# A change to a kernel

A Trainium2 kernel in Tile. Each change is traced through the code before it is run; then its result is given, and at the end why.

## The inputs

From the reference program:

~~~python
D_MODEL = 1024
BATCH = 1
SEQ = 512
DEPTH = 2
HEAD_DIM = 64
N_DIFF_HEADS = 6
DIFF_QK_DIM = HEAD_DIM // 2
N_GQA_HEADS = 6
N_GQA_KV_HEADS = 2
GQA_GROUP = N_GQA_HEADS // N_GQA_KV_HEADS
N_MEM_HEADS = 4
N_MEM = 256
GRID_W = 64
Q_BLOCK = 128
ROPE_THETA = 10000.0
NORM_EPS = 1e-6
DIFF_W = N_DIFF_HEADS * HEAD_DIM
GQA_W = N_GQA_HEADS * HEAD_DIM
GQA_KV_W = N_GQA_KV_HEADS * HEAD_DIM
MEM_W = N_MEM_HEADS * HEAD_DIM
D_MIX = DIFF_W + GQA_W + MEM_W
IN_SIZES = [DIFF_W, DIFF_W, DIFF_W, DIFF_W, GQA_W, GQA_KV_W, GQA_KV_W, GQA_W, MEM_W, MEM_W]
D_IN = sum(IN_SIZES)
IN_OFFSETS = [int(v) for v in np.cumsum(IN_SIZES)[:-1]]
N_MIXERS = 4
D_FF = 2816
EPS = 1e-6
S5_GROUP = 16
S5_GROUPS = D_MODEL // S5_GROUP
S5_STATE = 64
DT_MIN = 1e-3
DT_MAX = 1e-1
CONV_W = 31
GM_CHUNK = 128
GM_E = 2 * D_MODEL
GM_HEADS = 8
AT_HEADS = D_MODEL // HEAD_DIM
PATTERNS = ((128, 1), (512, 4), (2048, 16))
N_PATTERNS = len(PATTERNS)
BLOCK = 128
NUM_BUCKETS = 32
MAX_DISTANCE = 2048
def setup_inputs(seed=0):
    out = dict(first_inputs(seed))
    for name, value in second_inputs(seed + 1).items():
        if name != "x":
            out[name + "_2"] = value
    return out
def setup_inputs(seed=0):
    import zlib
    import numpy as np
    out = dict(_drawn_inputs(seed))
    spreads = {}
    factors = {'gqa_q_norm': 8.0,
     'gqa_k_norm': 8.0,
     'mem_norm': 8.0,
     's5_a_re_2': 200.0,
     's5_b_glu_2': 24.809,
     'cv_b_in_2': 8.0,
     'cv_dw_b_2': 6.848,
     'cv_ln_b_2': 8.0,
     'cv_b_out_2': 7.793,
     'diff_lambda': 4.411,
     'diff_subln': 8.0,
     's5_a_im_2': 38.928,
     's5_log_dt_2': 41.472,
     's5_b_re_2': 54.216,
     's5_b_im_2': 53.84,
     's5_c_re_2': 53.992,
     's5_c_im_2': 53.744}
    for name, (base, spread) in spreads.items():
        noise = np.random.default_rng([zlib.crc32(name.encode()), seed]).standard_normal(out[name].shape)
        drawn = base * np.exp(spread * noise) if base else spread * noise
        out[name] = __import__('jax').numpy.asarray(drawn.astype(out[name].dtype))
    for name, factor in factors.items():
        out[name] = (out[name] * factor).astype(out[name].dtype)
    return out
~~~

## The kernel

This version passes the check below. Parts that the changes do not touch are left out, as marked.

~~~python
import math
from contextlib import ExitStack
import concourse.bass as bass
import concourse.tile as tile
from concourse import mybir
from concourse.masks import make_identity
F32 = mybir.dt.float32
F32R = mybir.dt.float32r
I32 = mybir.dt.int32
AF = mybir.ActivationFunctionType
ALU = mybir.AluOpType
AX = mybir.AxisListType
P = 128
D = 1024
T = 4
# ... lines 16 to 54 left out
class Kern:
    def __init__(self, ctx, tc, aps):
        self.tc, self.nc, self.a = tc, tc.nc, aps
        nc = self.nc
        self.pool = ctx.enter_context(tc.tile_pool(name="sb", bufs=1))
        self.psp = ctx.enter_context(tc.tile_pool(name="ps", bufs=1, space=bass.MemoryType.PSUM))
        self.dram = ctx.enter_context(tc.tile_pool(name="dr", bufs=1, space=bass.MemoryType.DRAM))
        self.cnt = 0
        self.ident = self.sb([P, P], F32, "ident", 1)
# ... lines 64 to 74 left out
    def sb(self, shape, dt, tag, bufs):
        return self.pool.tile(shape, dt, tag=tag, bufs=bufs, name=self.name())
    def u4(self, shape, dt=F32):
        return self.sb(shape, dt, "u4", 10)
    def u8(self, shape, dt=F32):
        return self.sb(shape, dt, "u8", 6)
    def s2(self, shape, dt=F32):
        return self.sb(shape, dt, "s2", 5)
    def st(self, n):
        return self.sb([P, n], F32, "st", 24)
    def ps(self, tag, shape=None):
        bufs = {"big": 2, "pj": 1, "av": 1, "tp": 2}[tag]
        shape = shape or ([P, 2, 512] if tag == "big" else [P, 512])
        return self.psp.tile(shape, F32, tag=tag, bufs=bufs, name=self.name())
    def pjav(self):
        self.flip ^= 1
        return self.ps("pj" if self.flip else "av")
    def act(self, k):
        return (self.act0 if k < 4 else self.act1)[:, k % 4]
# ... lines 94 to 96 left out
        for k0, nk in _groups(kt, n):
            c = nk * n
            o = off + P * k0 * n
            raw = self.sb([P, 1024], F32, "raw", 2)
# ... lines 101 to 112 left out
    def splith(self, h, l, src):
        nc = self.nc
        nc.scalar.activation(h, src, AF.Copy)
        nc.vector.tensor_tensor(out=l, in0=src, in1=h.bitcast(F32), op=ALU.subtract)
# ... lines 117 to 133 left out
    def prenorm(self, xt, g, dest, t):
        nc = self.nc
        xn = self.u4([P, D])
        ss = self.st(1)
        nc.scalar.activation(xn, xt, AF.Square, accum_out=ss)
# ... lines 139 to 143 left out
    def to_parts(self, src, dst):
        nc = self.nc
        tp = self.ps("tp", [P, 4, P])
# ... lines 147 to 153 left out
    def chain(self, t, y0, ss0, ps1, gpost, mul, nxt, bias=None):
# ... lines 155 to 158 left out
        src = ps1
        if bias is not None:
            src = t1
            nc.vector.tensor_tensor(out=t1, in0=ps1, in1=bias[:, 512:1024], op=ALU.add)
        nc.scalar.activation(junk, src, AF.Square, accum_out=ss1)
# ... lines 164 to 172 left out
    def half0(self, ps, gpost, bias=None):
        nc = self.nc
        y0 = self.s2([P, 512])
        ss0 = self.st(1)
        src = ps
        if bias is not None:
            nc.vector.tensor_tensor(out=y0, in0=ps, in1=bias[:, 0:512], op=ALU.add)
            src = y0
        junk = y0 if bias is None else self.u4([P, 512])
        nc.scalar.activation(junk, src, AF.Square, accum_out=ss0)
        nc.vector.tensor_tensor(out=y0, in0=src, in1=gpost[:, 0:512], op=ALU.mult)
        return y0, ss0
    def gpost_tile(self, row):
        g = self.sb([P, D], F32, "gb", 1)
        self.nc.sync.dma_start(out=g, in_=self.a["gv"][row:row + 1, :].partition_broadcast(P))
        return g
    def out_proj(self, key0, key1, lhs, gpost, mul, nxt, bias=None):
        ws = list(self.load(key0))
        ys = []
        for t in range(T):
            ps = self.pjav()
            for k in range(8):
                self.mm3(ps, lhs(k, t), ws[k], k == 0, k == 7)
            ys.append(self.half0(ps, gpost, bias))
        ws = list(self.load(key1))
        for t in range(T):
            ps = self.pjav()
            for k in range(8):
                self.mm3(ps, lhs(k, t), ws[k], k == 0, k == 7)
            self.chain(t, *ys[t], ps, gpost, mul, nxt, bias)
    def ffn(self, i, s, nxt, hook=None):
        nc = self.nc
        gts = []
# ... lines 206 to 212 stand in the diff
                    pair = self.u8([P, 2, 2, 512], F32R)
                gt = pair[:, f % 2]
            sg = self.s2([P, 512])
            gg = self.s2([P, 512])
            nc.scalar.activation(sg, ps[:, 0], AF.Silu)
            nc.vector.tensor_tensor(out=gg, in0=sg, in1=ps[:, 1], op=ALU.mult)
            self.splith(gt[:, 0], gt[:, 1], gg)
            gts.append(gt)
        for f0 in range(0, NF, 2):
            if f0 == 0:
                ws = [list(self.load(("U", i, s, f))) for f in (0, 1)]
                pss = [self.ps("big") for f in (0, 1)]
                for hf in range(2):
                    c = slice(hf * 256, hf * 256 + 256)
# ... lines 227 to 233 left out
                if hook:
                    hook(0)
            else:
                for f in (f0, f0 + 1):
                    ws = list(self.load(("U", i, s, f)))
                    ps = self.ps("big")
# ... lines 240 to 244 left out
                    if hook:
                        hook(f - 1)
# ... lines 247 to 249 left out
        bg = [self.ps("big"), self.ps("big")]
# ... lines 251 to 255 left out
        b2 = self.ps("big")
        acc = [self.ps("pj"), self.ps("av"), b2[:, 0], b2[:, 1]]
# ... lines 258 to 268 left out
    def attn(self, l, nxt):
# ... lines 270 to 272 left out
        par = self.sb([P, 792], F32, "par", 1)
# ... lines 274 to 279 left out
        S = {}
# ... lines 281 to 297 left out
        def turn(st, lo, n, dst, t):
            tp = self.ps("tp", [P, 4, P])
# ... lines 300 to 302 left out
        def half_split(h, lo, src):
            act.activation(h, src, AF.Copy, scale=0.5)
            v.scalar_tensor_tensor(out=lo, in0=src, scalar=0.5, in1=h.bitcast(F32), op0=ALU.mult, op1=ALU.subtract)
# ... lines 306 to 310 left out
        def chunk_d(ci):
            qT = self.u8([P, 4, 512], F32R)
            kT = self.u8([P, 4, 512], F32R)
            vS = self.u4([P, T, 2, P], F32R)
            S["D", ci] = qT, kT, vS
            ws = list(self.load(("D", l, ci)))
            late = None
            for t in range(T):
                ps = self.ps("pj")
                yield from proj(ps[:, 0:384], self.atok(t), ws)
                ab = self.s2([P, 2, 256])
                for cs in range(2):
                    for qk in range(2):
                        o = 32 * cs + 16 * qk
                        v.tensor_tensor(
                            out=ab[:, cs, qk * P:qk * P + P].rearrange("p (g f) -> p g f", f=16),
                            in0=ps[:, qk * P:qk * P + P].rearrange("p (g f) -> p g f", f=16),
                            in1=rt[:, t, o:o + 16].unsqueeze(1).to_broadcast([P, 8, 16]), op=ALU.mult)
                self.splith(vS[:, t, :, 0:64], vS[:, t, :, 64:128], ps[:, 256:384].rearrange("p (h e) -> p h e", h=2))
                rq = self.s2([P, 8, 32])
                roped(ab.rearrange("p c (g h f) -> p c g h f", h=2, f=16), rq.rearrange("p g (h f) -> p g h f", h=2))
                yield
                if late:
                    late()
                st = self.u4([P, 8, P], F32R)
                for qk in range(2):
# ... lines 337 to 343 left out
                    self.splith(h, lo, s.unsqueeze(2).to_broadcast([P, 4, 2, 32]))
                def late(st=st, t=t):
                    turn(st, 0, 4, qT, t)
                    turn(st, 4, 4, kT, t)
            yield
            late()
            yield
        def chunk_g(ci):
            qT = self.u8([P, 3, 512], F32R)
            kT = self.u4([P, 2, 512], F32R)
            vS = self.s2([P, T, P], F32R)
            S["G", ci] = qT, kT, vS
            gcs = S["gcs"]
            ws = list(self.load(("G", l, ci)))
            late = None
            for t in range(T):
                ps = self.ps("pj")
# ... lines 361 to 372 stand in the diff
                v.tensor_tensor(out=xn, in0=q4, in1=r.unsqueeze(2).to_broadcast([P, 4, 64]), op=ALU.mult)
                ab = self.s2([P, 2, 4, 64])
                for cs in range(2):
                    v.tensor_tensor(out=ab[:, cs, 0:3], in0=xn[:, 0:3], in1=gcs[:, t, cs, 0].unsqueeze(1).to_broadcast([P, 3, 64]), op=ALU.mult)
                    v.tensor_tensor(out=ab[:, cs, 3], in0=xn[:, 3], in1=gcs[:, t, cs, 1], op=ALU.mult)
                rq = sq
                roped(ab.rearrange("p c h (a x f) -> p c (h a) x f", a=2, x=2), rq.rearrange("p h (a x f) -> p (h a) x f", a=2, x=2))
                yield
                st = self.u4([P, 5, P], F32R)
                self.splith(st[:, 0:3, 0:64], st[:, 0:3, 64:128], rq[:, 0:3])
                self.splith(st[:, 3].rearrange("p (c e) -> p c e", c=2), st[:, 4].rearrange("p (c e) -> p c e", c=2),
                            rq[:, 3].unsqueeze(1).to_broadcast([P, 2, 64]))
                def late(st=st, t=t):
                    turn(st, 0, 3, qT, t)
                    turn(st, 3, 2, kT, t)
            yield
            late()
            yield
        def chunk_mem():
            memT = [self.u8([P, 4, 2, 256], F32R) for _ in range(2)]
            gn = self.gain(4 + l)
            for m in range(2):
                mt = self.u4([P, D])
                nc.sync.dma_start(out=mt, in_=self.a["mem"][:, m * D:(m + 1) * D])
                self.prenorm(mt, gn, lambda k0: memT[k0 // 4][:, :, :, m * P:(m + 1) * P], m)
                yield
            kT = self.u8([P, 4, 2, 256], F32R)
            vS = self.u4([P, 2, 4, P], F32R)
            ws = list(self.load(("MKV", l)))
            for m in range(2):
                ps = self.ps("pj")
                yield from proj(ps, [[memT[k // 4][:, k % 4, p, m * P:(m + 1) * P] for p in range(2)] for k in range(8)], ws)
                st = self.u4([P, 4, 2, P], F32R)
                kv = ps[:, 0:256].rearrange("p (h e) -> p h e", h=4).unsqueeze(2).to_broadcast([P, 4, 2, 64])
                self.splith(st[:, :, 0].rearrange("p h (c e) -> p h c e", c=2), st[:, :, 1].rearrange("p h (c e) -> p h c e", c=2), kv)
                half_split(vS[:, m, :, 0:64], vS[:, m, :, 64:128], ps[:, 256:512].rearrange("p (h e) -> p h e", h=4))
                yield
# ... lines 410 to 416 left out
            for t in range(T):
                ps = self.ps("pj")
                yield from proj(ps[:, 0:256], self.atok(t), ws)
                st = self.s2([P, 4, P], F32R)
                q4 = ps[:, 0:256].rearrange("p (h e) -> p h e", h=4)
# ... lines 422 to 428 left out
                ps = self.ps("pj")
# ... lines 430 to 448 left out
        def unit_scores(u):
            kind, ci, hd, t0 = u["id"]
            if kind == "D":
                qT, kT, _ = S["D", ci]
                sc = self.ps("big")
# ... lines 454 to 456 left out
            elif kind == "G":
                qT, kT, _ = S["G", ci]
                sc = self.ps("big")
# ... lines 460 to 466 left out
            else:
                qT, kT, _ = S["M"]
                sc = self.ps("big", [P, T, 256])
# ... lines 470 to 483 left out
        def unit_turn(u):
# ... lines 485 to 487 left out
            if kind == "M":
                for q in range(2):
                    tp = self.ps("tp", [P, 2, 2, P])
# ... lines 491 to 500 left out
            for i in range(1 if kind == "D" else 2):
                c = slice((t0 + i) * P, (t0 + i + 1) * P)
                tp = self.ps("tp", [P, T, P])
# ... lines 504 to 510 left out
        def unit_av(u):
# ... lines 512 to 514 left out
            vS = S["M"][2] if kind == "M" else S[kind, ci][2]
            head = kind, ci, hd
            if head not in S:
                S[head] = self.ps("av")
            acc = S[head]
            nk = 2 if kind == "M" else T
            for hf in ((0, 1) if kind == "M" else (t0 // 2,)):
                c = slice(hf * 256, hf * 256 + 256)
                for kt in range(nk):
                    vs = {"D": lambda: vS[:, kt, hd], "G": lambda: vS[:, kt], "M": lambda: vS[:, kt, hd]}[kind]()
                    kp = kt + 2 * (hd % 2) if kind == "M" else kt
# ... lines 526 to 528 left out
        def unit_out(u):
# ... lines 530 to 535 left out
            o = self.ps("tp", [P, T, 64])
# ... lines 537 to 548 left out
            act.activation(os[:, 0], o, AF.Copy)
# ... lines 550 to 557 left out
            g.tensor_tensor(out=mh, in0=os[:, 0], in1=q.unsqueeze(2).to_broadcast([P, T, 64]), op=ALU.mult)
            g.tensor_tensor(out=mh, in0=mh, in1=sub.unsqueeze(1).to_broadcast([P, T, 64]), op=ALU.mult)
        for _ in chunk_d(0):
            pass
        tables()
        S["mix"] = self.sb([P, T, D], F32, "x", 1)
        pth = self.u8([P, T, 512], F32R)
        ptl = self.u8([P, T, 512], F32R)
        units = [dict(id=("D", ci, hd, t)) for ci in range(3) for hd in range(2) for t in range(T)]
        units += [dict(id=("G", ci, hd, t)) for ci in range(2) for hd in range(3) for t in (0, 2)]
        units += [dict(id=("M", 0, hd, 0)) for hd in range(4)]
        n = len(units)
        fill = [(8, chunk_d(1)), (16, chunk_d(2)), (24, chunk_g(0)), (30, chunk_g(1)), (36, chunk_mem()), (n + 6, chunk_gate(0))]
        def step(i):
            nonlocal fill
            k = 2
            while fill and k > 0:
                try:
                    next(fill[0][1])
# ... lines 577 to 579 left out
        def need(i):
            while fill and i < n and fill[0][0] <= i:
                for _ in fill[0][1]:
                    pass
                fill.pop(0)
        unit_scores(units[0])
        unit_scores(units[1])
        exps(units[0])
# ... lines 588 to 593 stand in the diff
            if 0 <= i - 1 < n:
                unit_low(units[i - 1])
            first = i < n and units[i]["id"][0] == "M" and units[i]["id"][2] == 0
            if first:
                unit_av(units[i - 1])
# ... lines 599 to 606 left out
        for _, f in fill:
            for _ in f:
                pass
        for _ in chunk_gate(1):
            pass
        self.x = self.sb([P, T, D], F32, "x", 1)
# ... lines 613 to 615 left out
    def round_(self, out, x, mul):
        m = 12582912.0
        self.nc.vector.tensor_scalar(out=out, in0=x, scalar1=mul, scalar2=m, op0=ALU.mult, op1=ALU.add)
        self.nc.vector.tensor_scalar(out=out, in0=out, scalar1=m, scalar2=None, op0=ALU.subtract)
    def stt(self, out, a, s, b, op0, op1):
        self.nc.vector.scalar_tensor_tensor(out=out, in0=a, scalar=s, in1=b, op0=op0, op1=op1)
    def small(self, n):
        return self.sb([P, n], F32, f"sm{n}", 10)
    def exp_(self, out, x, n):
        nc = self.nc
        v = nc.vector
        y, k, p, a, b = (self.small(n) for _ in range(5))
# ... lines 628 to 631 left out
        cs = [1.0 / 5040, 1.0 / 720, 1.0 / 120, 1.0 / 24, 1.0 / 6, 0.5, 1.0]
# ... lines 633 to 639 left out
        for src, dst in ((a, i), (b, j)):
# ... lines 641 to 644 left out
    def sincos(self, cos, sin, y, n):
# ... lines 646 to 649 left out
        rest = math.pi / 2 - c1
# ... lines 651 to 654 left out
        src = y
        for cc in (c1, c2, c3, c4):
            self.stt(r, q, -cc, src, ALU.mult, ALU.add)
            src = r
        v.tensor_tensor(out=z, in0=r, in1=r, op=ALU.mult)
        v.tensor_scalar(out=s, in0=z, scalar1=-1.9515295891e-4, scalar2=None, op0=ALU.mult)
        for cc in (8.3321608736e-3, -1.6666654611e-1):
# ... lines 662 to 665 left out
        for cc in (-1.388731625493765e-3, 4.166664568298827e-2, -0.5):
            self.stt(c, c, cc, z, ALU.add, ALU.mult)
        v.tensor_scalar(out=c, in0=c, scalar1=1.0, scalar2=None, op0=ALU.add)
        m, mm, od, ev = (self.small(n) for _ in range(4))
# ... lines 670 to 682 left out
        v.tensor_tensor(out=cos, in0=cos, in1=z, op=ALU.subtract)
    def lambdas(self):
        nc = self.nc
        lp = self.s2([P, 2, 4, 32])
        nc.sync.dma_start(out=lp, in_=self.a["lamp"].partition_broadcast(P))
        pr = self.s2([P, 2, 2, 32])
        for j in range(2):
            nc.vector.tensor_tensor(out=pr[:, :, j], in0=lp[:, :, 2 * j], in1=lp[:, :, 2 * j + 1], op=ALU.mult)
        s = self.sb([P, 4], F32, "lam", 1)
        nc.vector.tensor_reduce(out=s, in_=pr.rearrange("p l j e -> p (l j) e"), axis=AX.X, op=ALU.add)
        self.exp_(s, s, 4)
        self.neglam = self.sb([P, 2], F32, "nlam", 1)
        for l in range(2):
            lam0 = 0.8 - 0.6 * math.exp(-0.3 * l)
            nc.vector.tensor_tensor(out=self.neglam[:, l:l + 1], in0=s[:, 2 * l + 1:2 * l + 2], in1=s[:, 2 * l:2 * l + 1], op=ALU.subtract)
            nc.vector.tensor_scalar(out=self.neglam[:, l:l + 1], in0=self.neglam[:, l:l + 1], scalar1=lam0, scalar2=None, op0=ALU.subtract)
    def cmul(self, cr, ci, ar, ai, br, bi, n):
# ... lines 700 to 703 left out
        z, w = self.small(n), self.small(n)
        v.tensor_tensor(out=z, in0=ar, in1=bi, op=ALU.mult)
        v.tensor_tensor(out=w, in0=ai, in1=br, op=ALU.mult)
        v.tensor_tensor(out=cr, in0=x, in1=y, op=ALU.subtract)
# ... lines 708 to 716 stand in the diff
        ar, ai, ld = pr[:, 0], pr[:, 1], pr[:, 2]
# ... lines 718 to 736 stand in the diff
        v.reciprocal(out=den, in_=den)
        v.tensor_scalar(out=nr, in0=pw[:, 0, 0], scalar1=1.0, scalar2=None, op0=ALU.subtract)
        v.tensor_tensor(out=fr, in0=nr, in1=ar, op=ALU.mult)
        v.tensor_tensor(out=x, in0=pw[:, 0, 1], in1=ai, op=ALU.mult)
        v.tensor_tensor(out=fr, in0=fr, in1=x, op=ALU.add)
        v.tensor_tensor(out=f[:, 0], in0=fr, in1=den, op=ALU.mult)
        v.tensor_tensor(out=fi, in0=pw[:, 0, 1], in1=ar, op=ALU.mult)
        v.tensor_tensor(out=x, in0=nr, in1=ai, op=ALU.mult)
        v.tensor_tensor(out=fi, in0=fi, in1=x, op=ALU.subtract)
        v.tensor_tensor(out=f[:, 1], in0=fi, in1=den, op=ALU.mult)
        for a, b, c in ((0, 0, 1), (1, 0, 2), (1, 1, 3)):
            self.cmul(pw[:, c, 0], pw[:, c, 1], pw[:, a, 0], pw[:, a, 1], pw[:, b, 0], pw[:, b, 1], 32)
        v.tensor_tensor(out=self.mag, in0=self.mag, in1=self.mag, op=ALU.mult)
        v.tensor_tensor(out=self.mag, in0=self.mag, in1=self.mag, op=ALU.mult)
        self.cmul(u[:, 1, 0], u[:, 1, 1], u[:, 0, 0], u[:, 0, 1], u[:, 0, 0], u[:, 0, 1], 32)
        src = u[:, 1]
        for m in range(7):
            self.cmul(uc[:, m, 0], uc[:, m, 1], src[:, 0], src[:, 1], src[:, 0], src[:, 1], 32)
            src = uc[:, m]
        self.uc = uc
        bb = self.u8([P, 2, 32, 32])
        nc.sync.dma_start(out=bb, in_=self.a["s5b"])
        cc = self.u8([P, 2, 32, 32])
        nc.sync.dma_start(out=cc, in_=self.a["s5c"])
        for hf in range(2):
            js = slice(16 * hf, 16 * hf + 16)
            mt = self.u8([P, 2, 2, 16, 32])
            for m in range(2):
                for ri in range(2):
# ... lines 766 to 783 stand in the diff
                    v.tensor_tensor(out=mt[:, m, ri], in0=bb[:, ri, js], in1=pws(2 - t, m), op=ALU.mult)
            v.tensor_tensor(out=wt[:, 0, :, t], in0=mt[:, 0, 0], in1=mt[:, 1, 1], op=ALU.subtract)
# ... lines 786 to 910 stand in the diff
            z2 = self.u8([P, 2, 2, 512], F32R)
            for ff in range(2):
                f = 2 * f2 + ff
                ps = self.pjav()
# ... lines 915 to 917 left out
                sg, gf = self.s2([P, 512]), self.s2([P, 512])
                nc.scalar.activation(sg, ps, AF.Sigmoid, bias=bgl[:, f:f + 1])
                af = self.act(f)
                g.tensor_tensor(out=gf, in0=af[:, 0].bitcast(F32), in1=af[:, 1].bitcast(F32), op=ALU.add)
                v.tensor_tensor(out=gf, in0=gf, in1=sg, op=ALU.mult)
                self.splith(z2[:, ff, 0], z2[:, ff, 1], gf)
            zt.append(z2)
# ... lines 925 to 927 left out
    def conv(self, nxt):
        nc, v, g = self.nc, self.nc.vector, self.nc.gpsimd
        par = self.sb([P, 792], F32, "par", 1)
        cp = par[:, 0:288].rearrange("p (f e) -> p f e", f=8)
        nc.sync.dma_start(out=cp, in_=self.a["cvp"])
        wh = self.sb([P, 8, 31], F32R, "cvh", 1)
        wl = par[:, 288:536].rearrange("p (f e) -> p f e", f=8)
        v.tensor_copy(wh, cp[:, :, 5:36])
        v.tensor_tensor(out=wl, in0=cp[:, :, 5:36], in1=wh.bitcast(F32), op=ALU.subtract)
        ones = self.sb([P, P], F32, "ones", 1)
# ... lines 938 to 940 left out
        cs = []
        for f in range(8):
            ws = list(self.load(("CI", f)))
            ps = self.ps("big")
            halves = [slice(0, 256), slice(256, 512)] if f == 0 else [slice(0, 512)]
# ... lines 946 to 963 left out
            pc = self.ps("pj")
# ... lines 965 to 975 left out
            if mean is None:
                mean = self.ps("av")
            nc.tensor.matmul(mean, ones, a, start=(f == 0), stop=(f == 7))
        var = self.ps("pj")
        for f in range(8):
            v.scalar_tensor_tensor(out=cs[f], in0=mean, scalar=-1.0 / D, in1=cs[f], op0=ALU.mult, op1=ALU.add)
            sq = self.s2([P, 512])
            nc.scalar.activation(sq, cs[f], AF.Square)
            nc.tensor.matmul(var, ones, sq, start=(f == 0), stop=(f == 7))
        vd = self.s2([P, T, P])
        v.tensor_tensor(out=vd, in0=var.rearrange("p (t c) -> p t c", t=T), in1=self.ident.unsqueeze(1).to_broadcast([P, T, P]), op=ALU.mult)
# ... lines 987 to 990 left out
        v.tensor_tensor(out=vd, in0=self.ident.unsqueeze(1).to_broadcast([P, T, P]), in1=vc.unsqueeze(2).to_broadcast([P, T, P]), op=ALU.mult)
        rs = self.ps("pj")
        nc.tensor.matmul(rs, ones, vd.rearrange("p t c -> p (t c)"), start=True, stop=True)
        for f in range(8):
            v.tensor_tensor(out=cs[f], in0=cs[f], in1=rs, op=ALU.mult)
            s = self.s2([P, 512])
            nc.scalar.activation(s, cs[f], AF.Silu, scale=cp[:, f, 3:4], bias=cp[:, f, 4:5])
            af = self.act(f).rearrange("p r (t c) -> p r t c", t=T)
            self.splith(af[:, 0], af[:, 1], s.rearrange("p (c t) -> p t c", t=T))
# ... lines 1000 to 1002 left out
    def run(self, out, phases):
        nc = self.nc
        rows = {"a0": 0, "a1": 1, "f00": 6, "s5": 7, "f01": 8, "f10": 9, "cv": 10, "f11": 11}
        self.xsave = self.dram.tile([P, T, D], F32, name="xsave")
        xin = self.a["x"].rearrange("p (t d) -> p t d", t=T)
        self.x = self.sb([P, T, D], F32, "x", 1)
# ... lines 1009 to 1011 left out
        for t in range(T):
            self.prenorm(self.x[:, t], g, self.act_dest(t), t)
        self.xsrc = xin
        if "a0" in phases or "a1" in phases:
# ... lines 1016 to 1024 stand in the diff
            state = {}
            def nxt(t, last=last, following=following, state=state):
                if last:
                    nc.sync.dma_start(out=out[:, t * D:(t + 1) * D], in_=self.x[:, t])
# ... lines 1029 to 1032 left out
                    nc.sync.dma_start(out=self.xsave[:, t], in_=self.x[:, t])
                self.prenorm(self.x[:, t], state["g"], self.act_dest(t), t)
            if ph[0] == "a":
                self.attn(int(ph[1]), nxt)
                self.xsrc = self.xsave
# ... lines 1038 to 1049 stand in the diff
            else:
                self.conv(nxt)
def block_kernel(tc, W, x, mem, gv, hg, lamp, rope, s5p, s5d, s5b, s5c, s5g, cvp, out, phases=ALL):
    aps = dict(W=W, x=x, mem=mem, gv=gv, hg=hg, lamp=lamp, rope=rope, s5p=s5p, s5d=s5d, s5b=s5b, s5c=s5c, s5g=s5g, cvp=cvp)
    with ExitStack() as ctx:
        Kern(ctx, tc, aps).run(out, phases)
def _layout(np, a):
    from numpy import ascontiguousarray as cont
    W = np.empty(WSIZE, np.float32)
    def put(key, w):
        kt, n, off = PLAN[key]
        v = w.reshape(kt, P, n).transpose(1, 0, 2)
        for k0, nk in _groups(kt, n):
            o = off + P * k0 * n
            W[o:o + P * nk * n] = v[:, k0:k0 + nk].reshape(-1)
    for l in range(2):
        w = a["w_in"][l]
        dq, dk, dv, dg, gq, gk, gvv, gg, mq, mg = np.split(w, np.cumsum([384, 384, 384, 384, 384, 128, 128, 384, 256])[:9], axis=1)
        for i in range(3):
            c = slice(128 * i, 128 * i + 128)
# ... lines 1070 to 1079 left out
    for i in range(2):
        for s in range(2):
            w1, w3, w2 = a["ffn_w1_2"][i, s], a["ffn_w3_2"][i, s], a["ffn_w2_2"][i, s]
            for f in range(NF):
                c = slice(P * f, P * f + P)
# ... lines 1085 to 1112 left out
    cc, cs = tables(pos % 64, 32)
    q = 32.0 ** -0.5
    rope = np.concatenate([lc * q, lc, ls * q, ls, rc, cc, rs, cs], 1).astype(np.float32)
# ... lines 1116 to 1120 left out
    r["s5d"] = cont(a["s5_d_2"][0].reshape(2, 32, 16).transpose(0, 2, 1).reshape(32, 32))
# ... lines 1122 to 1136 left out
_ORDER = ["W", "x", "mem", "gv", "hg", "lamp", "rope", "s5p", "s5d", "s5b", "s5c", "s5g", "cvp"]
def kernel(**inputs):
# ... lines 1139 to 1141 left out
    arrays = _layout(_np, {k: _np.asarray(v) for k, v in inputs.items()})
    nc = _bacc.Bacc("TRN2", target_bir_lowering=False, num_devices=1)
    args, given = [], {}
    for name in _ORDER:
        v = arrays[name]
# ... lines 1147 to 1153 stand in the diff
~~~

## The check

Each version is built for the chip and then run in the instruction-level simulator with its race detector on. The run must end, and the outputs must be finite and agree with the reference within bounds. A version can fail by a data race, a semaphore race, a deadlock, NaN or inf, wrong values, a read of memory that it has not written, or a refusal by the build. The simulator fills memory that was never written with NaN and refuses most reads of bytes that still belong to an earlier tile. Tile gives a tile its slot at its first write; tiles of one tag take their slots in the order in which the code first writes them, while other ready work may be reordered; a deadlock over slots is found when the kernel is built.

## Change 1, to the kernel above

~~~diff
--- before.py
+++ after.py
@@ -206,7 +206,7 @@
         pair = None
         def gate(f, ps):
             nonlocal pair
-            if f < 10:
+            if f not in (4, 5) and f < 12:
                 gt = self.u4([P, 2, 512], F32R)
             else:
                 if f % 2 == 0:
@@ -361,12 +361,13 @@
                 yield from proj(ps[:, 0:320], self.atok(t), ws)
                 sq = self.s2([P, 4, 64])
                 xn = self.s2([P, 4, 64])
-                q4 = ps[:, 0:256].rearrange("p (h e) -> p h e", h=4)
-                act.activation(sq, q4, AF.Square)
+                q4 = xn
+                act.activation(xn, ps[:, 0:256].rearrange("p (h e) -> p h e", h=4), AF.Copy)
+                half_split(vS[:, t, 0:64], vS[:, t, 64:128], ps[:, 256:320])
+                g.tensor_tensor(out=sq, in0=xn, in1=xn, op=ALU.mult)
                 ss = self.st(4)
                 v.tensor_reduce(out=ss, in_=sq, axis=AX.X, op=ALU.add)
                 r = self.rsq(ss, 4, 64 * EPS, 8.0)
-                half_split(vS[:, t, 0:64], vS[:, t, 64:128], ps[:, 256:320])
                 yield
                 if late:
                     late()
@@ -588,6 +589,7 @@
         for i in range(n + 2):
             if i + 2 < n:
                 need(i + 2)
+            if i + 2 < n:
                 unit_scores(units[i + 2])
             if i + 1 < n:
                 exps(units[i + 1])
@@ -708,9 +710,10 @@
         v.tensor_tensor(out=ci, in0=z, in1=w, op=ALU.add)
     def s5_params(self):
         nc, v = self.nc, self.nc.vector
-        self.mats = self.dram.tile([4, P, 8, 1024], F32, name="mats")
-        prm = self.u4([P, 1024])
-        pr = prm[:, 0:96].rearrange("p (a j) -> p a j", a=3)
+        self.mats = self.dram.tile([8, P, 2, 4, 512], F32, name="mats")
+        prm = self.sb([P, 792], F32, "par", 1)
+        tmp = self.s2([P, 512])
+        pr = tmp[:, 0:96].rearrange("p (a j) -> p a j", a=3)
         nc.sync.dma_start(out=pr, in_=self.a["s5p"])
         self.s5d = self.sb([P, 32], F32, "s5d", 1)
         nc.sync.dma_start(out=self.s5d[96:128], in_=self.a["s5d"])
@@ -718,19 +721,19 @@
         dt, mag, t0 = self.small(32), self.small(32), self.small(32)
         self.exp_(dt, ld, 32)
         v.tensor_tensor(out=t0, in0=dt, in1=ar, op=ALU.mult)
-        self.mag = prm[:, 992:1024]
+        self.mag = self.sb([P, 32], F32, "mag", 1)
         self.exp_(self.mag, t0, 32)
-        uc = prm[:, 96:544].rearrange("p (m a j) -> p m a j", m=7, a=2)
+        uc = prm[:, 0:448].rearrange("p (m a j) -> p m a j", m=7, a=2)
         ang = self.small(32)
         v.tensor_tensor(out=ang, in0=dt, in1=ai, op=ALU.mult)
-        u = prm[:, 544:672].rearrange("p (m a j) -> p m a j", m=2, a=2)
+        u = tmp[:, 96:224].rearrange("p (m a j) -> p m a j", m=2, a=2)
         self.sincos(u[:, 0, 0], u[:, 0, 1], ang, 32)
-        self.pw = prm[:, 672:928].rearrange("p (m a j) -> p m a j", m=4, a=2)
+        self.pw = prm[:, 448:704].rearrange("p (m a j) -> p m a j", m=4, a=2)
         pw = self.pw
         for j in range(2):
             v.tensor_tensor(out=pw[:, 0, j], in0=self.mag, in1=u[:, 0, j], op=ALU.mult)
         den, nr, fr, fi, x = (self.small(32) for _ in range(5))
-        f = prm[:, 928:992].rearrange("p (a j) -> p a j", a=2)
+        f = prm[:, 704:768].rearrange("p (a j) -> p a j", a=2)
         v.tensor_tensor(out=den, in0=ar, in1=ar, op=ALU.mult)
         v.tensor_tensor(out=x, in0=ai, in1=ai, op=ALU.mult)
         v.tensor_tensor(out=den, in0=den, in1=x, op=ALU.add)
@@ -766,18 +769,18 @@
                     v.tensor_tensor(out=mt[:, m, ri], in0=bb[:, ri, js], in1=f[:, m, js].unsqueeze(2).to_broadcast([P, 16, 32]), op=ALU.mult)
             v.tensor_tensor(out=bb[:, 0, js], in0=mt[:, 0, 0], in1=mt[:, 1, 1], op=ALU.subtract)
             v.tensor_tensor(out=bb[:, 1, js], in0=mt[:, 0, 1], in1=mt[:, 1, 0], op=ALU.add)
-        nci = self.u4([P, 32, 32])
+        nci = self.sb([P, 32, 32], F32, "gb", 1)
         nc.gpsimd.tensor_scalar(out=nci, in0=cc[:, 1], scalar1=-1.0, scalar2=None, op0=ALU.mult)
         self.bb, self.cc, self.nci = bb, cc, nci
     def s5_batch(self, b):
         nc, v, g = self.nc, self.nc.vector, self.nc.gpsimd
-        js = slice(8 * b, 8 * b + 8)
+        js = slice(4 * b, 4 * b + 4)
         bb, cc, nci, pw = self.bb, self.cc, self.nci, self.pw
         def pws(k, m):
-            return pw[:, k, m, js].unsqueeze(2).to_broadcast([P, 8, 32])
-        wt = self.u8([P, 2, 8, T, 32])
-        wo = self.u8([P, 2, 8, T, 32])
-        mt = self.u8([P, 2, 2, 8, 32])
+            return pw[:, k, m, js].unsqueeze(2).to_broadcast([P, 4, 32])
+        wt = self.u4([P, 2, 4, T, 32])
+        td = self.u8([P, 4, 512])
+        mt = self.s2([P, 2, 2, 4, 32])
         for t in range(3):
             for m in range(2):
                 for ri in range(2):
@@ -786,125 +789,154 @@
             v.tensor_tensor(out=wt[:, 1, :, t], in0=mt[:, 0, 1], in1=mt[:, 1, 0], op=ALU.add)
         for ri in range(2):
             v.tensor_copy(wt[:, ri, :, 3], bb[:, ri, js])
-        kp = self.ps("av", [P, 8, 32])
-        for j in range(8):
-            nc.tensor.matmul(kp[:, j], wt[:, 0, j].rearrange("p t h -> p (t h)"), cc[:, 0, 8 * b + j], start=True, stop=False)
-            nc.tensor.matmul(kp[:, j], wt[:, 1, j].rearrange("p t h -> p (t h)"), nci[:, 8 * b + j], start=False, stop=True)
-        td = self.u8([P, 2, 1024])
-        tt = td[:, 0].rearrange("p (j t h) -> p j t h", j=8, t=T)
-        k0 = self.s2([P, 8, 32])
-        g.tensor_tensor(out=k0[96:128], in0=self.ident[96:128, 96:128].unsqueeze(1).to_broadcast([32, 8, 32]),
-                        in1=self.s5d[96:128, js].unsqueeze(2).to_broadcast([32, 8, 32]), op=ALU.mult)
-        v.tensor_tensor(out=k0[96:128], in0=k0[96:128], in1=kp[96:128], op=ALU.add)
+        k0 = self.s2([P, 4, 32])
+        g.tensor_tensor(out=k0[96:128], in0=self.ident[96:128, 96:128].unsqueeze(1).to_broadcast([32, 4, 32]),
+                        in1=self.s5d[96:128, js].unsqueeze(2).to_broadcast([32, 4, 32]), op=ALU.mult)
         g.memset(td[:, 0], 0.0)
-        for t2 in range(T):
-            for t in range(t2 + 1):
-                s = t + 3 - t2
-                src = k0[96:128] if s == 3 else kp[32 * s:32 * s + 32]
-                nc.scalar.activation(tt[32 * t:32 * t + 32, :, t2], src, AF.Copy)
-        d0 = td[:, 1].rearrange("p (j c) -> p j c", j=8)
-        g.tensor_copy(d0, self.mag[:, js].unsqueeze(2).to_broadcast([P, 8, P]))
+        d0 = td[:, 1].rearrange("p (j c) -> p j c", j=4)
+        g.tensor_copy(d0, self.mag[:, js].unsqueeze(2).to_broadcast([P, 4, P]))
         g.memset(d0[:, :, 0], 0.0)
-        nc.sync.dma_start(out=self.mats[b, :, 6:8], in_=td)
+        wo = td[:, 2:4].rearrange("p r (j t h) -> p r j t h", j=4, t=T)
         for t in range(T):
             for m in range(2):
                 for ri in range(2):
                     v.tensor_tensor(out=mt[:, m, ri], in0=cc[:, ri, js], in1=pws(t, m), op=ALU.mult)
             v.tensor_tensor(out=wo[:, 0, :, t], in0=mt[:, 0, 0], in1=mt[:, 1, 1], op=ALU.subtract)
             self.stt(wo[:, 1, :, t], mt[:, 0, 1], -1.0, mt[:, 1, 0], ALU.mult, ALU.subtract)
-        nc.sync.dma_start(out=self.mats[b, :, 2:4], in_=wo.rearrange("p r j t h -> p r (j t h)"))
-        wv = self.u8([P, 2, 8, P])
+        yield
+        kp = self.ps("av", [P, 4, 32])
+        for j in range(4):
+            nc.tensor.matmul(kp[:, j], wt[:, 0, j].rearrange("p t h -> p (t h)"), cc[:, 0, 4 * b + j], start=True, stop=False)
+            nc.tensor.matmul(kp[:, j], wt[:, 1, j].rearrange("p t h -> p (t h)"), nci[:, 4 * b + j], start=False, stop=True)
+        wv = self.u8([P, 4, 512])
         for ri in range(2):
-            for q in range(2):
-                tp = self.ps("tp", [P, 4, P])
-                for j in range(4):
-                    nc.tensor.transpose(tp[:, j], wt[:, ri, 4 * q + j].rearrange("p t h -> p (t h)"), self.ident)
-                nc.scalar.activation(wv[:, ri, 4 * q:4 * q + 4], tp, AF.Copy)
-        nc.sync.dma_start(out=self.mats[b, :, 0:2], in_=wv.rearrange("p r j c -> p r (j c)"))
-    def s5_phase(self, b):
-        nc, g = self.nc, self.nc.gpsimd
-        js = slice(8 * b, 8 * b + 8)
-        e = self.u8([P, 2, 8, P])
-        mt = self.u8([P, 2, 2, 8, 64])
+            tp = self.ps("tp", [P, 4, P])
+            for j in range(4):
+                nc.tensor.transpose(tp[:, j], wt[:, ri, j].rearrange("p t h -> p (t h)"), self.ident)
+            nc.scalar.activation(wv[:, ri], tp.rearrange("p j c -> p (j c)"), AF.Copy)
+        e = wv[:, 2:4].rearrange("p r (j c) -> p r j c", j=4)
         g.memset(e[:, 0, :, 0], 1.0)
         g.memset(e[:, 1, :, 0], 0.0)
+        m2 = self.u4([P, 2, 2, 4, 64])
         m = 1
         for s in range(7):
             for q in range(2):
-                pb = self.uc[:, s, q, js].unsqueeze(2).to_broadcast([P, 8, m])
+                pb = self.uc[:, s, q, js].unsqueeze(2).to_broadcast([P, 4, m])
                 for ri in range(2):
-                    g.tensor_tensor(out=mt[:, q, ri, :, 0:m], in0=e[:, ri, :, 0:m], in1=pb, op=ALU.mult)
-            g.tensor_tensor(out=e[:, 0, :, m:2 * m], in0=mt[:, 0, 0, :, 0:m], in1=mt[:, 1, 1, :, 0:m], op=ALU.subtract)
-            g.tensor_tensor(out=e[:, 1, :, m:2 * m], in0=mt[:, 0, 1, :, 0:m], in1=mt[:, 1, 0, :, 0:m], op=ALU.add)
+                    g.tensor_tensor(out=m2[:, q, ri, :, 0:m], in0=e[:, ri, :, 0:m], in1=pb, op=ALU.mult)
+            g.tensor_tensor(out=e[:, 0, :, m:2 * m], in0=m2[:, 0, 0, :, 0:m], in1=m2[:, 1, 1, :, 0:m], op=ALU.subtract)
+            g.tensor_tensor(out=e[:, 1, :, m:2 * m], in0=m2[:, 0, 1, :, 0:m], in1=m2[:, 1, 0, :, 0:m], op=ALU.add)
             m *= 2
-        nc.sync.dma_start(out=self.mats[b, :, 4:6], in_=e.rearrange("p r j c -> p r (j c)"))
+        nc.sync.dma_start(out=self.mats[b, :, 0], in_=wv)
+        tt = td[:, 0].rearrange("p (j t h) -> p j t h", j=4, t=T)
+        v.tensor_tensor(out=k0[96:128], in0=k0[96:128], in1=kp[96:128], op=ALU.add)
+        for t2 in range(T):
+            for t in range(t2 + 1):
+                s = t + 3 - t2
+                src = k0[96:128] if s == 3 else kp[32 * s:32 * s + 32]
+                nc.scalar.activation(tt[32 * t:32 * t + 32, :, t2], src, AF.Copy)
+        nc.sync.dma_start(out=self.mats[b, :, 1], in_=td)
+        yield
     def s5(self, nxt):
         nc, v, g = self.nc, self.nc.vector, self.nc.gpsimd
         xs = [self.u4([P, 8, T, 32]) for _ in range(4)]
         bgl = self.sb([P, 8], F32, "bgl", 1)
         nc.sync.dma_start(out=bgl, in_=self.a["s5g"])
-        for ch in range(2):
+        def w_in(ch):
             ws = list(self.load(("SI", ch)))
             for t in range(T):
-                ps = self.pjav()
+                ps = self.ps("pj")
                 for k, a in enumerate(self.atok(t)):
                     self.mm3(ps, a, ws[k], k == 0, k == 7)
                 for hf in range(2):
                     nc.scalar.activation(xs[2 * ch + hf][:, :, t], ps[:, hf * 256:hf * 256 + 256].rearrange("p (j h) -> p j h", h=32), AF.Copy)
-        for b in range(4):
-            x = xs[b]
-            wv = self.u8([P, 2, 8, P])
-            nc.sync.dma_start(out=wv, in_=self.mats[b, :, 0:2].rearrange("p r (j c) -> p r j c", j=8))
-            cs = self.u8([P, 2, 1024])
-            nc.sync.dma_start(out=cs, in_=self.mats[b, :, 4:6])
-            td = self.u8([P, 2, 1024])
-            nc.sync.dma_start(out=td, in_=self.mats[b, :, 6:8])
-            wo = self.u8([P, 2, 8, P])
-            nc.sync.dma_start(out=wo, in_=self.mats[b, :, 2:4].rearrange("p r (j c) -> p r j c", j=8))
-            for q in range(2):
-                c = slice(512 * q, 512 * q + 512)
-                tp = self.ps("tp", [P, 4, P])
+                yield
+        N = [dict() for _ in range(8)]
+        def block(n):
+            return xs[n // 2][:, 4 * (n % 2):4 * (n % 2) + 4]
+        def enter(n):
+            s = N[n]
+            s["wv"] = wv = self.u8([P, 4, 512])
+            nc.sync.dma_start(out=wv, in_=self.mats[n, :, 0])
+            s["td"] = td = self.u8([P, 4, 512])
+            nc.sync.dma_start(out=td, in_=self.mats[n, :, 1])
+            x = block(n)
+            tp = self.ps("tp", [P, 4, P])
+            for j in range(4):
+                nc.tensor.transpose(tp[:, j], x[:, j].rearrange("p t h -> p (t h)"), self.ident)
+            s["u"] = u = self.s2([P, 4, P])
+            nc.scalar.activation(u, tp, AF.Copy)
+            s["vv"] = vv = self.ps("big")
+            for ri in range(2):
                 for j in range(4):
-                    nc.tensor.transpose(tp[:, j], x[:, 4 * q + j].rearrange("p t h -> p (t h)"), self.ident)
-                u = self.s2([P, 4, P])
-                nc.scalar.activation(u, tp, AF.Copy)
-                vv = self.ps("big")
-                for ri in range(2):
-                    for j in range(4):
-                        nc.tensor.matmul(vv[:, ri, j * P:j * P + P], wv[:, ri, 4 * q + j], u[:, j], start=True, stop=True)
-                m1, m2, r = self.u4([P, 2, 512]), self.u4([P, 2, 512]), self.u4([P, 2, 512])
-                cb = cs[:, 0, c].unsqueeze(1).to_broadcast([P, 2, 512])
-                sb = cs[:, 1, c].unsqueeze(1).to_broadcast([P, 2, 512])
-                v.tensor_tensor(out=m1, in0=vv, in1=cb, op=ALU.mult)
-                v.tensor_tensor(out=m2, in0=vv, in1=sb, op=ALU.mult)
-                g.tensor_tensor(out=m1[:, 0], in0=m1[:, 0], in1=m2[:, 1], op=ALU.add)
-                g.tensor_tensor(out=m1[:, 1], in0=m1[:, 1], in1=m2[:, 0], op=ALU.subtract)
-                for ri in range(2):
-                    v.tensor_tensor_scan(out=r[:, ri], data0=td[:, 1, c], data1=m1[:, ri], initial=0.0, op0=ALU.mult, op1=ALU.add)
-                v.tensor_tensor(out=m1, in0=r, in1=cb, op=ALU.mult)
-                v.tensor_tensor(out=m2, in0=r, in1=sb, op=ALU.mult)
-                s4 = r.rearrange("p r (j c) -> p r j c", j=4)
-                a4 = m1.rearrange("p r (j c) -> p r j c", j=4)
-                b4 = m2.rearrange("p r (j c) -> p r j c", j=4)
-                g.tensor_tensor(out=s4[:, 0, :, 1:P], in0=a4[:, 0, :, 0:P - 1], in1=b4[:, 1, :, 0:P - 1], op=ALU.subtract)
-                g.tensor_tensor(out=s4[:, 1, :, 1:P], in0=a4[:, 1, :, 0:P - 1], in1=b4[:, 0, :, 0:P - 1], op=ALU.add)
-                g.memset(s4[:, :, :, 0], 0.0)
-                yp = self.pjav()
-                for j in range(4):
-                    o = yp[:, j * P:j * P + P]
-                    jj = 4 * q + j
-                    nc.tensor.matmul(o, u[:, j], td[:, 0, jj * P:jj * P + P], start=True, stop=False)
-                    nc.tensor.matmul(o, s4[:, 0, j], wo[:, 0, jj], start=False, stop=False)
-                    nc.tensor.matmul(o, s4[:, 1, j], wo[:, 1, jj], start=False, stop=True)
-                gb = x[:, 4 * q:4 * q + 4].rearrange("p j t h -> p (j t h)")
-                for j in range(4):
-                    nc.scalar.activation(gb.rearrange("p (t j h) -> p j t h", t=T, j=4)[:, j], yp[:, j * P:j * P + P].rearrange("p (t h) -> p t h", t=T), AF.Gelu_apprx_tanh)
-                f = 2 * b + q
-                tp = self.ps("tp", [P, 4, P])
-                for t in range(T):
-                    nc.tensor.transpose(tp[:, t], gb[:, t * P:t * P + P], self.ident)
-                af = self.act(f)
-                self.splith(af[:, 0], af[:, 1], tp.rearrange("p t c -> p (t c)"))
+                    nc.tensor.matmul(vv[:, ri, j * P:j * P + P], wv[:, ri, j * P:j * P + P], u[:, j], start=True, stop=True)
+        def rotate(n):
+            s = N[n]
+            wv, td, vv = s["wv"], s["td"], s["vv"]
+            m1, m2, r = self.u4([P, 2, 512]), self.u4([P, 2, 512]), self.u4([P, 2, 512])
+            cb = wv[:, 2].unsqueeze(1).to_broadcast([P, 2, 512])
+            sb = wv[:, 3].unsqueeze(1).to_broadcast([P, 2, 512])
+            v.tensor_tensor(out=m1, in0=vv, in1=cb, op=ALU.mult)
+            v.tensor_tensor(out=m2, in0=vv, in1=sb, op=ALU.mult)
+            g.tensor_tensor(out=m1[:, 0], in0=m1[:, 0], in1=m2[:, 1], op=ALU.add)
+            v.tensor_tensor(out=m1[:, 1], in0=m1[:, 1], in1=m2[:, 0], op=ALU.subtract)
+            for ri in (1, 0):
+                v.tensor_tensor_scan(out=r[:, ri], data0=td[:, 1], data1=m1[:, ri], initial=0.0, op0=ALU.mult, op1=ALU.add)
+            s["r"], s["m1"], s["m2"] = r, m1, m2
+        def rotate_back(n):
+            s = N[n]
+            r, m1, m2, wv = s["r"], s["m1"], s["m2"], s["wv"]
+            cb = wv[:, 2].unsqueeze(1).to_broadcast([P, 2, 512])
+            sb = wv[:, 3].unsqueeze(1).to_broadcast([P, 2, 512])
+            v.tensor_tensor(out=m1, in0=r, in1=cb, op=ALU.mult)
+            v.tensor_tensor(out=m2, in0=r, in1=sb, op=ALU.mult)
+            s4 = r.rearrange("p r (j c) -> p r j c", j=4)
+            a4 = m1.rearrange("p r (j c) -> p r j c", j=4)
+            b4 = m2.rearrange("p r (j c) -> p r j c", j=4)
+            g.memset(s4[:, :, :, 0], 0.0)
+            g.tensor_tensor(out=s4[:, 0, :, 1:P], in0=a4[:, 0, :, 0:P - 1], in1=b4[:, 1, :, 0:P - 1], op=ALU.subtract)
+            v.tensor_tensor(out=s4[:, 1, :, 1:P], in0=a4[:, 1, :, 0:P - 1], in1=b4[:, 0, :, 0:P - 1], op=ALU.add)
+            s["s4"] = s4
+        def leave(n):
+            s = N[n]
+            u, td, s4 = s["u"], s["td"], s["s4"]
+            yp = self.ps("av")
+            for j in range(4):
+                o = yp[:, j * P:j * P + P]
+                c = slice(j * P, j * P + P)
+                nc.tensor.matmul(o, u[:, j], td[:, 0, c], start=True, stop=False)
+                nc.tensor.matmul(o, s4[:, 0, j], td[:, 2, c], start=False, stop=False)
+                nc.tensor.matmul(o, s4[:, 1, j], td[:, 3, c], start=False, stop=True)
+            s["gb"] = gb = block(n).rearrange("p j t h -> p (j t h)")
+            for j in range(4):
+                nc.scalar.activation(gb.rearrange("p (t j h) -> p j t h", t=T, j=4)[:, j], yp[:, j * P:j * P + P].rearrange("p (t h) -> p t h", t=T), AF.Gelu_apprx_tanh)
+        def turned(n):
+            gb = N[n]["gb"]
+            tp = self.ps("tp", [P, 4, P])
+            for t in range(T):
+                nc.tensor.transpose(tp[:, t], gb[:, t * P:t * P + P], self.ident)
+            af = self.act(n)
+            self.splith(af[:, 0], af[:, 1], tp.rearrange("p t c -> p (t c)"))
+        for _ in w_in(0):
+            pass
+        rest = w_in(1)
+        stages = (enter, rotate, rotate_back, leave, turned)
+        late = []
+        for i in range(8 + len(stages) - 1):
+            for k in reversed(range(len(stages))):
+                if 0 <= i - k < 8:
+                    if k == 4 and i - k < 4 and rest is not None:
+                        late.append(i - k)
+                        continue
+                    stages[k](i - k)
+            if i < 4:
+                next(rest)
+            if i == 3:
+                rest = None
+            if rest is None:
+                for n in late:
+                    turned(n)
+                late = []
         zt = []
         for f2 in range(4):
             ws = list(self.load(("SG", f2)))
@@ -1016,9 +1048,9 @@
             self.lambdas()
         if "s5" in phases and "f00" not in phases:
             self.s5_params()
-            for b in range(4):
-                self.s5_batch(b)
-                self.s5_phase(b)
+            for b in range(8):
+                for _ in self.s5_batch(b):
+                    pass
         for i, ph in enumerate(phases):
             last = i == len(phases) - 1
             following = None if last else phases[i + 1]
@@ -1038,12 +1070,15 @@
             elif ph[0] == "f":
                 hook = None
                 if ph == "f00" and "s5" in phases:
-                    def hook(f):
+                    def hook(f, gens=[]):
                         if f == 0:
                             self.s5_params()
-                        elif f <= 4:
-                            self.s5_batch(f - 1)
-                            self.s5_phase(f - 1)
+                        elif f <= 9:
+                            if f <= 8:
+                                gens.append(self.s5_batch(f - 1))
+                                next(gens[-1])
+                            if f > 1:
+                                next(gens[f - 2])
                 self.ffn(int(ph[1]), int(ph[2]), nxt, hook)
             elif ph == "s5":
                 self.s5(nxt)
@@ -1147,7 +1182,7 @@
         given[f"in_{name}"] = v
         args.append(nc.dram_tensor(f"in_{name}", v.shape, mybir.dt.from_np(v.dtype), kind="ExternalInput").ap())
     args.append(nc.dram_tensor("out_0", (P, T * D), F32, kind="ExternalOutput").ap())
-    with tile.TileContext(nc) as tc:
+    with tile.TileContext(nc, schedule_with_timeline_sim=True) as tc:
         block_kernel(tc, *args)
     r = _run(nc, [given], core_ids=[0])
     return r.results[0]["out_0"].reshape(1, 512, D)
~~~

### Trace

1. Hunks in order.
 - `gate`: f=4,5 move to a `u8` pair and f=10,11 move to `u4`.
 - `chunk_g`: PSUM is copied into `xn`, `half_split` comes earlier, and the square runs on GpSimd.
 - The unit loop has its test split in two.
 - `s5_params`: `prm` moves to tag `par` (792 columns), scratch `tmp` is `s2`, `mag` gets its own tag, and `nci` uses tag `gb`.
 - `s5_batch`: 8 generators of 4 groups each, `mats` [8,P,2,4,512], with `wt`/`m2` in `u4`, `td`/`wv` in `u8`, `mt`/`k0` in `s2`, and `kp` in `av`.
 - `s5`: a five-stage pipeline.
 - `run`: a hook over generators.
 - `TileContext` gets a timeline flag.

2. Gate totals, with f from 0 to 21. The `u4` tiles are f=0..3 and 6..11, which is 10 of 10. The `u8` pairs are (4,5) and (12,13) to (20,21), which is 6 of 6. At f=4, `f % 2 == 0` makes the pair and f=5 reads the same one. At f=12 a new pair starts, so no stale pair is used.

3. Hook order: hook(0) runs after f=0,1, and hook(f-1) runs at f. hook(1) makes gens[0] and runs its first part. hook(2) makes gens[1], then `next(gens[0])`. hook(8) makes gens[7], then steps gens[6]. hook(9) steps gens[7] at f=10. A final `yield` ends each generator's second part, so no StopIteration rises. hook(10) and later do nothing.

4. Can `u4` run out? Take gate(f) before hook(f-1), the fuller case.
 - At f=9: gts 0..3 and 6..9 are 8, plus `wt` of batch 6 and `wt` of batch 7, giving 10.
 - `m2` of batch 6 comes next. Its first write follows the last reads of that batch's `wt` (the `kp` matmuls and `nc.tensor.transpose(tp[:, j], wt...`), so the count is 8+1+1=10.
 - At f=10: 9 gts plus `wt` of batch 7 make 10. Then `m2` replaces `wt`, 10 again.
 - At f=11: 10 gts and no batch tile.

 It is full but never 11. `nci` and `prm` having left `u4` is what makes this fit.

5. `u8` in the same stretch: `bb`, `cc`, pair(4,5), `td` of batch n-1, `td` of batch n, and `wv` of batch n-1 make 6 of 6. In `s5_params` there are `bb`, `cc` and a temporary `mt`. At f=12 `bb` and `cc` have had their last readers, by hook(9), so five more pairs fit. `s2`: `k0` of n-1, `mt` and `k0` of n are 3, and gate adds `sg`, `gg` beside one `k0`. That is under 5.

6. Borrowed tags. Is `gb` wanted by a gpost while `nci` lives? The printed start of `ffn` up to the loop makes no gpost, and the last `nci` read is in hook(9), so a later gpost only waits for it. `par` is otherwise taken by `attn` and `conv`, on either side of f00 and s5. The columns are uc 0:448, pw 448:704 and f 704:768, inside 792. In `tmp`, pr is 0:96 and u is 96:224. Nothing reads `tmp` after `s5_params`, because batches use `uc`, `pw` and `mag`, not `pr` or `u`. New space is 128 bytes for `mag`; the `gb` tile is 1024 floats as before.

7. Coverage of DRAM blocks. `wv[:, 0:2]` is written by two activations. `e` is planes 2 and 3: column 0 by memset, then m=1,2,4..64 fills 1..127. `td` plane 0 has memset plus blocks, plane 1 the copy plus zero column, planes 2 and 3 all four t of `wo`. Each DMA comes after all the writes to its own tile, so no NaN is stored. `kp` is [P,4,32] in one bank. Each j's start/stop pair closes before the next j starts, and columns are disjoint. By the Trainium skill's PSUM page a new start clears bits, not data, so the finished groups keep their sums.

8. Shapes: `pws` gives [P,4,32], matching `mt[:, m, ri]`. `tt[32*t:..., :, t2]` is [32,4,32], as are `k0[96:128]` and `kp[32*s:...]`. GpSimd operands (`td`, `e`, `m2`, `k0`, `xn`, `sq`, `s4`) are all SBUF, as its lack of PSUM access demands.

9. s5 pipeline. Block n is `xs[n // 2][:, 4*(n%2):...]`, groups 4n..4n+3, equal to `js` of batch n. Per i the order is turned(i-4), leave(i-3), rotate_back(i-2), rotate(i-1), enter(i).
 - `u8` at enter: wv(i-1), td(i-1), td(i-2), plus two new, is 5.
 - `u4` at rotate: 4 xs, r of i-2, plus 3, is 8.
 - `s2`: three `u`.
 - `big`: vv(i-1) is read by rotate before enter(i) writes the other, and there are two slots.

 Last trip, i=11: only turned(7) runs.

10. Does turned overwrite `act` while `w_in(1)` still reads `atok`? Trips i=0..3 call `next(rest)` four times, one per t, each with its copies before the `yield`. turned(0) occurs at i=4, when `rest` is None, so `late` stays empty and is harmless. enter(4) at i=4 reads xs[2], complete after i=3. xs[1] for n=2,3 comes from `w_in(0)`. Gelu overwrites block n in leave, after enter's transposes of it.

11. rotate_back: `g.memset(s4[:, :, :, 0], 0.0)` now precedes the shifted writes, but both multiplications reading `r` are ahead of it, and Tile orders write after read. Scan data0 is `td[:, 1]`, zero at each group's first column, so groups restart.

12. `chunk_g`. `xn` is written by Copy, read by GpSimd, then rescaled in place with `in0=q4`, elementwise at equal addresses. Across the first yield, `xn` and `sq` are now both live, where only `sq` was. With both G `vS` tiles that is 4 of 5 in `s2`. Would a unit step need two `s2` at once there? `os` in `unit_out` may be one; its lines and those of `exps` are left out, so this stays open. The segment after the yield reaches `vS`×2, `xn`, `sq`, `ab` = 5, the same peak as before.

13. The split `if` in the unit loop has the same condition twice, hence no effect. `schedule_with_timeline_sim=True` names an option whose effect the Trainium skill does not say. It is not evidence of a fault.

14. Weighing: no printed line shows a fault. The tightest places are the full `u4` counts at f=9 and f=10, closed by `wt`'s last transposes preceding `m2`, the full `u8` count at f=9, and the longer life of `xn` in `s2`, which only unseen unit lines could turn into a slot deadlock. The forecast is that the version passes, with deadlock the main alternative.

Verdict before the run: it passes the check (chance of passing: 78 in 100).

### Result

The version passed the check.

## Why change 1 passed

A near version deadlocked:

~~~text
DeadlockException: Deadlock detected!
Tile t2104_12321 (needed by I-12322, InstDMACopy from kernel.py::187) is waiting for a slot of tag 'gb' of pool 'sb' (bufs=1); all of that tag's slots are held by t1822_10462.
Tile t1656_9040 (needed by I-9047, InstTensorTensor from kernel.py::787) is waiting for a slot of tag 'u4' of pool 'sb' (bufs=10); all of that tag's slots are held by t1467_7778, t1470_7785, t1473_7793, t1555_8050, t1563_8113, t1577_8233, t1596_8433, t1615_8633, t1634_8833, t1653_9033.
[cut]
~~~

From that version to this one:

~~~diff
--- before.py
+++ after.py
@@ -207,5 +207,5 @@
         def gate(f, ps):
             nonlocal pair
-            if f < 10:
+            if f not in (4, 5) and f < 12:
                 gt = self.u4([P, 2, 512], F32R)
             else:
@@ -712,6 +712,7 @@
         nc, v = self.nc, self.nc.vector
         self.mats = self.dram.tile([8, P, 2, 4, 512], F32, name="mats")
-        prm = self.u4([P, 1024])
-        pr = prm[:, 0:96].rearrange("p (a j) -> p a j", a=3)
+        prm = self.sb([P, 792], F32, "par", 1)
+        tmp = self.s2([P, 512])
+        pr = tmp[:, 0:96].rearrange("p (a j) -> p a j", a=3)
         nc.sync.dma_start(out=pr, in_=self.a["s5p"])
         self.s5d = self.sb([P, 32], F32, "s5d", 1)
@@ -721,17 +722,17 @@
         self.exp_(dt, ld, 32)
         v.tensor_tensor(out=t0, in0=dt, in1=ar, op=ALU.mult)
-        self.mag = prm[:, 992:1024]
+        self.mag = self.sb([P, 32], F32, "mag", 1)
         self.exp_(self.mag, t0, 32)
-        uc = prm[:, 96:544].rearrange("p (m a j) -> p m a j", m=7, a=2)
+        uc = prm[:, 0:448].rearrange("p (m a j) -> p m a j", m=7, a=2)
         ang = self.small(32)
         v.tensor_tensor(out=ang, in0=dt, in1=ai, op=ALU.mult)
-        u = prm[:, 544:672].rearrange("p (m a j) -> p m a j", m=2, a=2)
+        u = tmp[:, 96:224].rearrange("p (m a j) -> p m a j", m=2, a=2)
         self.sincos(u[:, 0, 0], u[:, 0, 1], ang, 32)
-        self.pw = prm[:, 672:928].rearrange("p (m a j) -> p m a j", m=4, a=2)
+        self.pw = prm[:, 448:704].rearrange("p (m a j) -> p m a j", m=4, a=2)
         pw = self.pw
         for j in range(2):
             v.tensor_tensor(out=pw[:, 0, j], in0=self.mag, in1=u[:, 0, j], op=ALU.mult)
         den, nr, fr, fi, x = (self.small(32) for _ in range(5))
-        f = prm[:, 928:992].rearrange("p (a j) -> p a j", a=2)
+        f = prm[:, 704:768].rearrange("p (a j) -> p a j", a=2)
         v.tensor_tensor(out=den, in0=ar, in1=ar, op=ALU.mult)
         v.tensor_tensor(out=x, in0=ai, in1=ai, op=ALU.mult)
@@ -769,5 +770,5 @@
             v.tensor_tensor(out=bb[:, 0, js], in0=mt[:, 0, 0], in1=mt[:, 1, 1], op=ALU.subtract)
             v.tensor_tensor(out=bb[:, 1, js], in0=mt[:, 0, 1], in1=mt[:, 1, 0], op=ALU.add)
-        nci = self.u4([P, 32, 32])
+        nci = self.sb([P, 32, 32], F32, "gb", 1)
         nc.gpsimd.tensor_scalar(out=nci, in0=cc[:, 1], scalar1=-1.0, scalar2=None, op0=ALU.mult)
         self.bb, self.cc, self.nci = bb, cc, nci
~~~

The riskiest place is tag `u4` (bufs=10) in the first `ffn`, where every `gt` stays held until the loop over f ends.

In the near version `if f < 10:` puts each early `gt` in `u4`, together with `prm` and `nci`. The names fit this: t1467 and t1470 are the gates of f=0 and 1, t1473 is `prm`, t1555 is `nci`, and t1563 to t1653 are the gates of f=2 to 7. That makes ten. The waiter t1656_9040, an InstTensorTensor, is then likely `wt` of batch 5, made three names after f=7's `gt`. `prm` and `nci` wait for later batches and the gates for the loop's end, so nothing frees a slot. The `gb` line likely follows from the stalled `ffn`.

This version moves `prm` to `par` and `nci` to `gb`, and `f not in (4, 5) and f < 12` spares two slots at f=5 to 9 and one at f=10, where the last batch ends. At f=9 there are 8 gates plus `wt` of batches 6 and 7. `m2` of batch 6 takes the slot that batch's `wt` leaves. At f=11 the ten gates stand alone. With the old gate line alone kept, ten gates would fill `u4` at f=9 while batch 7 still needs `wt` (not run).

The deciding rule, a slot given at first write and in code order within a tag, comes from the check's statement; the message shows only that the tag's ten slots were all held.

On a chip. No chip run of this version is shown, and a pass in the simulator leaves that open.

The trace in hindsight. The forecast was right. Step 4 decided it: its counts of 10 at f=9, f=10 and f=11 recount correctly, and it named the departure of `nci` and `prm` as what makes room. Step 2 gave the gate totals, 10 in `u4` and 6 in `u8`. The pass settles the doubt in step 12 over `xn` living longer in `s2`: no slot deadlock arises there. It also settles step 13, since the timeline option did not break the build. Step 12 left `unit_out` and `exps` open because their lines are not printed, and step 6 rested partly on unprinted users of `gb` and `par`.

To carry over. When helper work is interleaved into a loop that keeps its tiles, count each shared tag at every trip, with the kept tiles, the helper's long-lived parameters and its per-batch tiles together, up to the helper's last batch.
